# A change to a kernel

A Trainium2 kernel in Tile. Each change is traced through the code before it is run; then its result is given, and at the end why.

## The inputs

From the reference program:

~~~python
D_MODEL = 1024
BATCH = 1
SEQ = 256
DEPTH = 1
A_HEADS = 8
A_KV_HEADS = 2
A_HEAD_DIM = 64
IDX_HEADS = 8
IDX_DIM = 64
TOPK_MAX = 256
B_HEADS = 8
B_HEAD_DIM = 64
A_WIDTH = A_HEADS * A_HEAD_DIM
B_WIDTH = B_HEADS * B_HEAD_DIM
MIX_WIDTH = A_WIDTH + B_WIDTH
A_KV_WIDTH = A_KV_HEADS * A_HEAD_DIM
IDX_Q_WIDTH = IDX_HEADS * IDX_DIM
IN_SPLITS = (A_WIDTH, A_KV_WIDTH, A_KV_WIDTH, IDX_Q_WIDTH, IDX_DIM, IDX_HEADS,
             B_WIDTH, B_WIDTH, B_WIDTH, B_HEADS)
IN_COLS = sum(IN_SPLITS)
Q_BLOCK = 128
N_GROUPS = 4
EXPERTS_PER_GROUP = 8
N_EXPERTS = N_GROUPS * EXPERTS_PER_GROUP
TOPK_EXPERT = 2
D_FF_EXPERT = D_MODEL // 4
N_MOD = 6
EPS = 1e-6
HG_HEADS = 4
HG_KDIM = 128
HG_VDIM = 128
HG_WIDTH = HG_HEADS * HG_KDIM
CHUNK = 32
LRU_WIDTH = 512
LRU_BLOCKS = 8
LRU_BLOCK_DIM = LRU_WIDTH // LRU_BLOCKS
CONV_WIDTH = 4
LRU_C = 8.0
D_MIX = HG_WIDTH + LRU_WIDTH
D_IN = 4 * HG_WIDTH + 2 * LRU_WIDTH
D_FF = -(-8 * D_MODEL // (3 * 256)) * 256
def setup_inputs(seed=0):
    out = dict(first_inputs(seed))
    for name, value in second_inputs(seed + 1).items():
        if name != "x":
            out[name + "_2"] = value
    return out
def setup_inputs(seed=0):
    import zlib
    import numpy as np
    out = dict(_drawn_inputs(seed))
    spreads = {}
    factors = {'g_mix': 2.753,
     'g_out_a': 8.0,
     'g_out_b': 8.0,
     'g_ffn': 7.174,
     'b_group': 8.0,
     'b_router': 8.0,
     'g_final': 15.637,
     'mix_norm_w_2': 3.579,
     'hg_norm_w_2': 24.143,
     'lru_ba_2': 55.975,
     'lru_bx_2': 40.81,
     'ffn_norm_w_2': 13.013,
     'final_norm_w_2': 7.468,
     'conv_b_2': 5.985}
    for name, (base, spread) in spreads.items():
        noise = np.random.default_rng([zlib.crc32(name.encode()), seed]).standard_normal(out[name].shape)
        drawn = base * np.exp(spread * noise) if base else spread * noise
        out[name] = __import__('jax').numpy.asarray(drawn.astype(out[name].dtype))
    for name, factor in factors.items():
        out[name] = (out[name] * factor).astype(out[name].dtype)
    return out
~~~

## The kernel

This version passes the check below. Parts that the changes do not touch are left out, as marked.

~~~python
from contextlib import ExitStack
import concourse.bass as bass
import concourse.tile as tile
from concourse import mybir
from concourse._compat import with_exitstack
FT = mybir.dt.float32
FR = mybir.dt.float32r
BF = mybir.dt.bfloat16
I32 = mybir.dt.int32
AF = mybir.ActivationFunctionType
OP = mybir.AluOpType
AX = mybir.AxisListType
PSUM = bass.MemoryType.PSUM
T = 256
D = 1024
EPS = 1e-6
NEG = -(2.0 ** 100)
GONE = -3.0e38
SLOTS = 32
NEXP = 32
YF = 2
RAW1 = 11
HALVES = ((0, 512), (512, 512))
LAST = ((0,512),(512,384),(896,128))
RING = [1, 1, 2, 2, 1, 1, 1, 1, 1, 2, 1, 1, 2, 2, 1, 1, 3, 3, 3, 3, 3, 3]
@with_exitstack
def tile_block(ctx: ExitStack, tc: tile.TileContext, A, out):
    nc = tc.nc
    pe, act, dve, pool = nc.tensor, nc.scalar, nc.vector, nc.gpsimd
    def dram(name, off, ap):
        a = A[name]
        return bass.AP(tensor=a.tensor, offset=a.offset + off, ap=ap)
    const = ctx.enter_context(tc.tile_pool(name="const", bufs=1))
# ... lines 34 to 41 stand in the diff
        n = 1
        for s in shape:
            n *= s
        t = raw.tile([128, RAW], FT, name=name, tag="raw")
        v = t[:, :n]
        if len(shape) == 2:
            v = v.rearrange("p (a b) -> p a b", a=shape[0])
        for i, s_ in enumerate(src):
            n = shape[0] // len(src)
            tc.keep_in_program_order(nc.sync.dma_start(v[:, n * i:n * i + n] if len(src) > 1 else v, s_))
        for _ in range(2):
            if trickle:
                dst, src_ = trickle.pop(0)
                tc.keep_in_program_order(nc.sync.dma_start(dst, src_))
        return v
    def load_cols(name, dname, width, c0, n, j0, nj):
        return load(name, (nj, n), dram(dname, j0 * width + c0,
                                        [[8 * width, 128], [width, nj], [1, n]]))
    holding = []
    def held(ins):
        if holding:
            tc.keep_in_program_order(ins)
        return ins
    def f32(ap):
        return ap.bitcast(FT)
    def hilo(hi, lo, src, eng=dve):
        held(act.activation(hi, src, AF.Copy))
        held(eng.tensor_tensor(lo, src, f32(hi), op=OP.subtract))
    def split(src, name, n, eng=dve):
        hi = spl.tile([128, 1024], FR, name=name + "h", tag="hi")[:, :n]
        lo = spl.tile([128, 1024], FR, name=name + "l", tag="lo")[:, :n]
        hilo(hi, lo, src, eng)
        return hi, lo
    def held_pe(ins):
        if len(holding) > 1:
            tc.keep_in_program_order(ins)
    def mm(o, lhsT, rhs, start, stop):
        ins = pe.matmul(o, lhsT, rhs, start=start, stop=stop, skip_group_check=True)
        held_pe(ins)
        return ins.ins
    def warm(n):
        if n:
            p = bank([128, 128], "p_warm")
            for _ in range(n):
                tc.keep_in_program_order(
                    pe.matmul(p, ident, ones, start=True, stop=True, skip_group_check=True))
    def mm3(o, lh, rh, start, stop):
        mm(o, lh[0], rh[0], start, False)
        mm(o, lh[0], rh[1], False, False)
        mm(o, lh[1], rh[0], False, stop)
    c8 = const.tile([128, 8], FT, name="c8")
    act.dma_start(c8, dram("c", 0, [[8, 128], [1, 8]]))
    bcol = const.tile([128, 6, 8], FT, name="bcol")
    act.dma_start(bcol, dram("b_ada", 0, [[8, 128], [D, 6], [1, 8]]))
    gcol = const.tile([128, 2, 8], FT, name="gcol")
    act.dma_start(gcol[:, 0], dram("g_mix", 0, [[8, 128], [1, 8]]))
    wada = {}
    def ada_piece(v):
        w = wada.setdefault(v, [])
        q = len(w)
        w.append(load(f"wada{v}_{q}", (2, D), dram("w_ada", 2 * q * 6 * D + v * D,
                                                   [[8 * 6 * D, 128], [6 * D, 2], [1, D]])))
    WIN = 2896
    def win_load(c0, n):
        return [load_cols(f"win{c0}_{k}", "w_in", WIN, c0, n, 4 * k, 4) for k in range(2)]
    xt = const.tile([128, 2, D], FT, name="xt")
    modrow = const.tile([128, 2, D], FT, name="modrow")
    pool.memset(modrow, 0.0)
    p2 = ExitStack()
    pr2 = ExitStack()
    raw2 = pr2.enter_context(tc.tile_pool(name="raw2", bufs=RING.count(2)))
    p1 = ExitStack()
    a1 = p1.enter_context(tc.tile_pool(name="a1", bufs=1, side="right"))
    spl = p1.enter_context(tc.tile_pool(name="spl1", bufs=3, side="right"))
    a0 = p1.enter_context(tc.tile_pool(name="a0", bufs=1, side="right"))
    iqT = a1.tile([128, 4, T], FT, name="iqT", tag="iq")
    bqT = a1.tile([128, 4, T], FT, name="bqT", tag="bq")
    hTh = raw2.tile([128, 8, T], FR, name="hTh", tag="raw2")
    hTl = raw2.tile([128, 8, T], FR, name="hTl", tag="raw2")
    bkv = raw2.tile([128, 2, 4, T], FT, name="bkv", tag="raw2")
# ... lines 122 to 125 left out
    for _ in range(4):
        ada_piece(0)
    tc.keep_in_program_order(nc.sync.dma_start(xt, dram("x", 0, [[D, 128], [128 * D, 2], [1, D]])))
    for _ in range(4):
        ada_piece(1)
    def small_load(dst, src):
        trickle.append((dst, src))
# ... lines 133 to 169 left out
    for name in 'bq bq bk 2 2 bk bv bv 3 aq kv 2 2 3 3 aq 3 4 4 4 4 5 5 5 5'.split():
        if name == "kv":
            w_kv = load_cols("wkv", "w_in", WIN, 512, 256, 0, 8)
        elif name in COLS:
            c0, n = COLS[name]
            k = len(later[name])
            later[name].append(load_cols(f"win{c0}_{k}", "w_in", WIN, c0, n, 4 * k, 4))
# ... lines 177 to 179 left out
    def wob_load():
        for i in range(2):
            wo.append(load(f"wob{i}", (2, D), dram("w_out", (512 + 256 * i) * D,
                                                  [[D, 128], [128 * D, 2], [1, D]])))
    ORDER = [[4 * q + c for c in range(4)] for q in range(NEXP // 4)]
    loads = [(e, k) for u in ORDER for k in "gud" for e in u]
    W, last = {}, []
    def load_experts(n):
        for _ in range(n):
            if not loads:
                return
            i = len(W)
            e, k = loads.pop(0)
            name = {"g": "w_gate", "u": "w_up", "d": "w_down"}[k]
            shape = (2, D) if k == "d" else (8, 256)
            n = RING[i % len(RING)]
            pool_, tag = (raw, "raw") if n == 1 else (raw2, "raw2") if n == 2 else (raw3, "raw3")
            t = pool_.tile([128, RAW], FT, name=f"e{k}", tag=tag)
            v = t.rearrange("p (a b) -> p a b", a=shape[0])
            if k == "d" and e in ORDER[-1]:
                last.append((v, name, e))
                if len(last) == 4:
                    for o, w in LAST:
                        for v_, n_, e_ in last:
                            tc.keep_in_program_order(
                                nc.sync.dma_start(v_[:, :, o:o + w],
                                                  dram(n_, e_ * D * 256 + o, [[2048, 128], [D, 2], [1, w]])))
            else:
                tc.keep_in_program_order(
                    nc.sync.dma_start(v, dram(name, e * D * 256, [[2048, 128], [shape[1], shape[0]], [1, shape[1]]])))
            W[e, k] = v
    def woa_load():
        for i in range(2):
# ... lines 213 to 218 left out
            wo.append(v)
# ... lines 220 to 270 left out
    dve.tensor_copy(csr, cs[:, :, None].to_broadcast([128, 8, 32]))
# ... lines 272 to 306 left out
    def gate_row_end():
        m = modrow[:, 1]
        b = [bank([128, 512], "p_row") for _ in range(2)]
# ... lines 310 to 319 left out
    def rstd_of(ssq, n, name, post=None):
        t = small.tile(list(ssq.shape), FT, name=name + "s", tag="ns")
        held(act.activation(t, ssq, AF.Sqrt, bias=epsc[:, 0:1], scale=1.0 / n))
        r = post if post is not None else small.tile(list(ssq.shape), FT, name=name + "r", tag="nr")
# ... lines 324 to 332 left out
    def transposes(src, by_column=False):
        out_ = [bank([128, 2, T], "p_tr") for _ in range(4)]
# ... lines 335 to 356 left out
    for _ in g0:
# ... lines 358 to 362 left out
    xTb = [bank([128, 2, T], "p_tr") for _ in range(4)]
# ... lines 364 to 366 left out
    for _ in g1:
# ... lines 368 to 387 left out
    def proj_fm(w, dst, scale, perm=False):
        banks = []
        for jp in range(4):
# ... lines 391 to 401 left out
            def prod(hi, lo, jp=jp):
                if jp == 0:
                    banks.extend(bank([128, 2, T], "p_w") for _ in range(2))
# ... lines 405 to 427 left out
    def proj_bv():
        pvb = []
        for jp in range(4):
# ... lines 431 to 433 left out
            def prod(hi, lo, jp=jp):
                if jp == 0:
                    pvb.extend(bank([128, 512], "p_bv") for _ in range(2))
# ... lines 437 to 446 left out
    def proj_kv():
        pk = []
        for jq in range(2):
            def cut(jq=jq):
                return split(w_kv[:, 4 * jq:4 * jq + 4, :].rearrange("p a b -> p (a b)"), "wkv", 1024)
            def prod(hi, lo, jq=jq):
                if jq == 0:
                    pk.append(bank([128, 2, T], "p_akv"))
# ... lines 455 to 463 left out
    def turn_x(t):
        b = [bank([128, 4, 128], "p_tr") for _ in range(2)]
# ... lines 466 to 476 left out
    def proj_out(part_, oh, ol, rs):
        acc, kept = [], []
        for r in range(4):
            def cut(r=r):
                return split(wo[2 * part_ + r // 2][:, r % 2], "wo", 1024)
            def prod(hi, lo, r=r):
                if r == 0:
                    acc.extend([bank([128, 512], "p_wo") for _ in range(2)] for _ in range(2))
                kept.append((hi, lo))
# ... lines 486 to 495 left out
                if part_ and r == 3:
                    holding.extend([True, True])
                for r_, t in first_half_first(r, 4):
                    ts = slice(t * 128, t * 128 + 128)
                    hi, lo = kept[r_]
                    for half in range(2):
                        hs = slice(half * 512, half * 512 + 512)
                        mm3(acc[t][half], (oh[:, r_, ts], ol[:, r_, ts]), (hi[:, hs], lo[:, hs]), r_ == 0, r_ == 3)
                        if part_ and r == r_ == 3:
                            if t == 0:
                                add(t, half)
                            elif half == 0:
                                trb.append(turn_x(0))
                if r == 3:
                    if part_:
                        del holding[:]
                        add_outs.append(add)
# ... lines 513 to 517 left out
    def forget():
# ... lines 519 to 528 left out
        dve.tensor_tensor(z, iw[:, :, 8:16], p[:, None, :].to_broadcast([128, 2, 8]), op=OP.add)
# ... lines 530 to 540 left out
        dve.tensor_tensor_scan(cum, ones[0:8, 0:1].to_broadcast([8, T]), p, 0.0, op0=OP.mult, op1=OP.add)
# ... lines 542 to 553 left out
    def indexer(t):
# ... lines 555 to 562 left out
        banks = [bank([128, hpb, n], "p_dot") for _ in range(nb)]
# ... lines 564 to 592 left out
    def attn(kind, t):
# ... lines 594 to 602 left out
        banks = [bank([128, hpb, n], "p_sc") for _ in range(nb)]
# ... lines 604 to 620 left out
        P = prob1 if t else a0.tile([128, 8, n], FT, name=kind + "P", tag="P0")
# ... lines 622 to 625 left out
        for i, b in enumerate(banks):
# ... lines 627 to 634 left out
            for k in range(hpb):
                h = i * hpb + k
                act.activation(P[:, h], b[:, k], AF.Exp, bias=bias[:, h:h + 1], accum_out=sm[:, h:h + 1])
            if t == 0 or i % 2:
                yield
        for g in range(2):
            g4 = slice(4 * g, 4 * g + 4)
            dve.reciprocal(rc[:, g4], sm[:, g4])
            dve.tensor_tensor(P[:, g4], P[:, g4], rc[:, g4, None].to_broadcast([128, 4, n]), op=OP.mult)
            yield
        PT = a1.tile([128, t + 1, 8, 128], FT, name=kind + "PT", tag="PT", bufs=1)
        for g in range(2):
            for kb in range(t + 1):
                b = bank([128, 4, 128], "p_pt")
                for i in range(4):
                    pe.transpose(b[:, i], P[:, 4 * g + i, kb * 128:kb * 128 + 128], ident)
# ... lines 651 to 672 left out
        dve.tensor_tensor(ov, po, g_[:, :, None].to_broadcast([128, 4, 128]), op=OP.mult)
# ... lines 674 to 687 left out
    def tick(n):
        for gens, todo in ((late, pace[0]), (row5, pace[1])):
            while gens and todo:
# ... lines 691 to 693 left out
                except StopIteration:
                    gens.pop(0)
        for _ in range(n):
            while side:
                g = side.pop(0)
# ... lines 699 to 704 left out
    def main(steps, n):
        for cut, prod in steps:
            r = cut()
            pend.append(lambda r=r, prod=prod: prod(*r))
            if len(pend) > ahead[0]:
                pend.pop(0)()
                tick(n)
    def flush():
        while pend:
            pend.pop(0)()
    st = proj_fm(w_iq, iqT, 1.0)
# ... lines 716 to 718 left out
    pend.append(lambda: m0(*r0_))
    def loads1():
        wob_load()
        woa_load()
        load_experts(len(RING) - RING.count(3))
# ... lines 724 to 729 left out
    def rstd_b():
        oa.extend([a1.tile([128, 4, T], FR, name="oaT", tag="iq"), a1.tile([128, 4, T], FR, name="oaL", tag="bq")])
# ... lines 732 to 736 left out
    def router_weights():
# ... lines 738 to 741 left out
        dve.tensor_tensor(wr, wr, af[:, :, None].to_broadcast([128, 8, 36]), op=OP.mult)
# ... lines 743 to 745 left out
        dve.tensor_copy(rbb, rb.to_broadcast([36, 128]))
# ... lines 747 to 752 left out
    work = {"i": st, "k": proj_ik(), "q": proj_fm(w_bq, bqT, 0.125), "b": proj_fm(w_bk, bkT, 1.0), "v": proj_bv(),
# ... lines 754 to 756 left out
            "H": gate_out(), "T": turn_rows(), "W": loads1(), "R": rstd_b(), "S": rstd_a(),
# ... lines 758 to 770 left out
    assert all(next(g, None) is None for g in work.values())
# ... lines 772 to 774 left out
    rbr = const_["rbr"]
    p1.close()
    m1 = p2.enter_context(tc.tile_pool(name="m1", bufs=1, side="right", reuse_waits="tile"))
    raw3 = p2.enter_context(tc.tile_pool(name="raw3", bufs=RING.count(3), side="right", reuse_waits="tile"))
    load_experts(RING.count(3))
    xn2 = m1.tile([128, 2, D], FT, name="xn2")
    lg = m1.tile([128, 2, 36], FT, name="lg")
    le32 = m1.tile([128, 2, NEXP], FT, name="le32", tag="le32")
    iota1 = m1.tile([128, 2 * SLOTS], FT, name="iota1")
    pool.iota(iota1, pattern=[[1, 2 * SLOTS]], base=1, channel_multiplier=0,
              allow_small_or_imprecise_dtypes=True)
    gone = m1.tile([128, 2, NEXP], FT, name="gone", tag="gone")
    selb = m1.tile([128, 2, NEXP], BF, name="selb")
    pos1 = m1.tile([128, 2, NEXP], FT, name="pos1")
    rs2 = m1.tile([128, 2], FT, name="rs2")
    ss2 = m1.tile([128, 2, 2], FT, name="ss2")
    q2 = m1.tile([128, 2], FT, name="q2")
    gmx = m1.tile([128, 2], FT, name="gmx")
    gsel = m1.tile([128, 2, 2, 4], FT, name="gsel")
    gfi = m1.tile([128, 2], FT, name="gfi")
    top = m1.tile([128, 2, 8], FT, name="top")
    xg = m1.tile([128, 8, 128], FT, name="xg")
    XG = [xg[:, 0:4], xg[:, 4:8]]
    xh = [XG,
          [m1.tile([128, 4, 128], FT, name="h2", tag="yf", bufs=YF) for _ in range(2)]]
    hot = [m1.tile([128, 2, 4, SLOTS], FT, name=f"hot{i}") for i in range(2)]
    P0 = hot[0]
    pos_ = bank([128, 2, NEXP], "p_pos")
    halves = [slice(0, 512), slice(512, 1024)]
    lgb = [None, None]
    def square(t, half):
        held(act.activation(xn2[:, t, halves[half]], xt[:, t, halves[half]], AF.Square,
                            accum_out=ss2[:, t, half:half + 1]))
    def rstd(t, step):
        if step == 0:
            held(dve.tensor_scalar(q2[:, t:t + 1], ss2[:, t, 0:1], 1.0 / D, EPS, op0=OP.mult, op1=OP.add))
            held(act.activation(ss2[:, t, 1:2], ss2[:, t, 1:2], AF.Sqrt, bias=q2[:, t:t + 1], scale=1.0 / D))
        else:
            held(dve.reciprocal(rs2[:, t:t + 1], ss2[:, t, 1:2]))
    xnj = xn2.rearrange("p t (j n) -> p t j n", j=8)
    def normed(t):
        held(act.activation(xnj[:, t], xt[:, t].rearrange("p (n j) -> p j n", j=8), AF.Copy,
                            scale=rs2[:, t:t + 1]))
    def turned(t, half):
        if half:
            held(act.activation(xh[t][1], trb[t][1], AF.Copy))
        else:
            held(dve.tensor_copy(xh[t][0], trb[t][0]))
    def logits(t):
        lgb[t] = bank([128, 36], "p_lg")
        for j in range(8):
            mm(lgb[t], xh[t][j // 4][:, j % 4], wr[:, j], j == 0, j == 7)
    def groups(t):
        l_ = lg[:, t]
        m_, f_, c_, d_ = gmx[:, t:t + 1], gfi[:, t:t + 1], gsel[:, t, 0], gsel[:, t, 1]
        held(dve.scalar_tensor_tensor(l_, lgb[t], rs2[:, t:t + 1], rbr, op0=OP.mult, op1=OP.add))
        held(dve.tensor_reduce(m_, l_[:, 0:4], axis=AX.X, op=OP.max))
        held(dve.scalar_tensor_tensor(c_, l_[:, 0:4], m_, rev, op0=OP.is_equal, op1=OP.mult))
        held(dve.tensor_reduce(f_, c_, axis=AX.X, op=OP.max))
        held(dve.tensor_scalar(d_, c_, f_, -2.0e38, op0=OP.not_equal, op1=OP.mult))
    def experts(t):
        held(dve.tensor_tensor(le32[:, t].rearrange("p (g e) -> p g e", g=4),
                               lg[:, t, 4:36].rearrange("p (g e) -> p g e", g=4),
                               gsel[:, t, 1, :, None].to_broadcast([128, 4, 8]), op=OP.add))
        held(dve.max(top[:, t], le32[:, t]))
        held(dve.tensor_copy(top2[:, t, 0:2], top[:, t, 0:2]))
        held(dve.match_replace(gone[:, t], top2[:, t], le32[:, t], GONE))
        held(dve.tensor_scalar(selb[:, t], gone[:, t], GONE, None, op0=OP.is_equal))
    def rank(t):
        if t:
            mm(pos_[:, 1], oneb, selb[:, 0], False, False)
        mm(pos_[:, t], trib, selb[:, t], t == 0, True)
    def places(t):
        held(dve.scalar_tensor_tensor(pos1[:, t], pos_[:, t], 1.0, selb[:, t], op0=OP.add, op1=OP.mult))
        held(dve.tensor_tensor(P0[:, t], iota1[:, None, 0:SLOTS].to_broadcast([128, 4, SLOTS]),
                               pos1[:, t, 0:4, None].to_broadcast([128, 4, SLOTS]), op=OP.is_equal))
    PP = {0: P0.rearrange("p t e s -> p t (e s)")}
    xgb = [bank([128, 4, 128], "p_xg") for _ in range(2)]
    def gather_t(t, js):
        for j in js:
# ... lines 855 to 861 stand in the diff
    rstd(0, 0)
    rstd(0, 1)
    add_out(1, 0)
    turned(0, 0)
    turned(0, 1)
    normed(0)
    add_out(1, 1)
    logits(0)
    trb.append(turn_x(1))
    square(1, 0)
    square(1, 1)
    rstd(1, 0)
    groups(0)
    turned(1, 0)
    turned(1, 1)
    rstd(1, 1)
    normed(1)
    warm(1)
    experts(0)
    logits(1)
    rank(0)
    warm(2)
    places(0)
    gather_t(0, range(6))
    groups(1)
    experts(1)
    rank(1)
    gather_t(0, range(6, 8))
    places(1)
    gather_t(1, range(8))
# ... lines 892 to 906 stand in the diff
                j = 4 * jq + jj
                if jj % 2:
                    held(act.activation(to[jq][:, jj], b[:, jj], AF.Identity, bias=bf_[:, j:j + 1],
                                        scale=af[:, j:j + 1]))
                else:
                    held(dve.tensor_scalar(to[jq][:, jj], b[:, jj], af[:, j:j + 1], bf_[:, j:j + 1],
                                           op0=OP.mult, op1=OP.add))
    gather(0, xgb)
    del holding[:]
    p = bank([128, NEXP], "p_cnt")
    mm(p, oneb, selb[:, 0], True, False)
    mm(p, oneb, selb[:, 1], False, True)
    counts = m1.tile([128, 2, NEXP], FT, name="counts", tag="gone")[:, 0]
    dve.tensor_copy(counts, p)
    nv = m1.tile([128, 2, 2], FT, name="nv")
    dve.tensor_scalar(nv[:, 0], gmx, -1.0, None, op0=OP.mult)
    dve.tensor_scalar(nv[:, 1], top[:, :, 0], -1.0, None, op0=OP.mult)
    pg = m1.tile([128, 2], FT, name="pg")
    w1 = m1.tile([128, 2], FT, name="w1")
    comb = le32
    for t in range(2):
        act.activation(gsel[:, t, 0], lg[:, t, 0:4], AF.Exp, bias=nv[:, 0, t:t + 1], accum_out=pg[:, t:t + 1])
        act.activation(w1[:, t:t + 1], top[:, t, 1:2], AF.Exp, bias=nv[:, 1, t:t + 1])
        act.activation(comb[:, t], le32[:, t], AF.Exp, bias=nv[:, 1, t:t + 1])
    dve.tensor_scalar(w1, w1, 1.0, None, op0=OP.add)
    dve.tensor_tensor(w1, w1, pg, op=OP.mult)
    dve.reciprocal(w1, w1)
    for t in range(2):
        dve.scalar_tensor_tensor(comb[:, t], comb[:, t], w1[:, t:t + 1], selb[:, t], op0=OP.mult, op1=OP.mult)
    nu = len(ORDER)
    REST = 6
    top1 = m1.tile([128, nu + 2], FT, name="top1")
    dve.tensor_reduce(top1[:, 0:nu], counts.rearrange("p (u e) -> p u e", u=nu), axis=AX.X, op=OP.max)
    dve.tensor_tensor(top1[:, nu:nu + 1], top1[:, 0:1], top1[:, nu - 1:nu], op=OP.max)
    dve.tensor_scalar(top1[:, nu:nu + 1], top1[:, nu:nu + 1], float(SLOTS), None, op0=OP.add)
    dve.tensor_reduce(top1[:, nu + 1:nu + 2], top1[:, 1:nu + 1], axis=AX.X, op=OP.max)
    dve.scalar_tensor_tensor(top1[:, REST:REST + 1], top1[:, nu + 1:nu + 2], -float(SLOTS), top1[:, REST:REST + 1],
                             op0=OP.add, op1=OP.max)
    cnti = m1.tile([128, nu + 2], I32, name="cnti")
    dve.tensor_copy(cnti, top1)
    class Unit:
        pass
    def gate_up(st, k):
        if k == "g":
            st.b = bank([128, 512], "p_gu")
        o = 0 if k == "g" else 256
# ... lines 953 to 962 stand in the diff
        for t in range(2):
            mm(b[:st.n, t], P[:, t], ident, t == 0, t == 1)
        st.PT = m1.tile([128, 2, 128], FT, name="PTs", tag="PTs", bufs=2)
        act.activation(st.PT[:st.n], b[:st.n], AF.Copy)
        b = bank([128, 1], "p_cs")
        for t in range(2):
            for c, e in enumerate(st.es):
                s0 = SLOTS * c
                mm(b[SLOTS * c:SLOTS * c + SLOTS], P[:, t, s0:s0 + SLOTS], comb[:, t, e:e + 1], t == 0, t == 1)
        st.cs = m1.tile([128, 1], FT, name="cslot", bufs=2)
# ... lines 973 to 981 stand in the diff
        for f in range(2):
            pe.transpose(b[:, f, :st.n], st.s[:st.n, f::2], ident[:st.n, :st.n])
        st.aT = m1.tile([128, 2, 128], FT, name="aT", tag="aT", bufs=2)
        act.activation(st.aT[:, :, :st.n], b[:, :, :st.n], AF.Copy)
    def down(st, pieces=HALVES):
        for o, w in pieces:
            hs = slice(o, o + w)
            b = bank([128, 512], "p_dn")[:, :w]
            for f in range(2):
                for c, e in enumerate(st.es):
                    cs_ = slice(SLOTS * c, SLOTS * c + SLOTS)
                    mm(b[cs_], st.aT[:, f, cs_], W[e, "d"][:, f, hs], f == 0, f == 1)
            yf = m1.tile([128, 512], FT, name="yf", tag="yf", bufs=YF)[:st.n, :w]
            held(dve.scalar_tensor_tensor(yf, b[:st.n], st.cs[:st.n], modrow[:st.n, 1, hs], op0=OP.mult, op1=OP.mult))
            st.y[o] = yf
    def scatter(st, pieces=HALVES):
        for o, w in pieces:
            for t in range(2):
                hs = slice(o, o + w)
                b = bank([128, 512], "p_sc")[:, :w]
                mm(b, st.PT[:st.n, t], st.y[o], True, True)
                held(dve.tensor_add(xt[:, t, hs], xt[:, t, hs], b))
    def fallback():
        rv = nc.values_load(cnti[0:1, nu + 1:nu + 2])
        with tc.If(rv > 2 * SLOTS):
            over = m1.tile([128, 2, NEXP], FT, name="over", tag="gone")
            for cap, es in ((1, slice(0, 4)), (2, slice(4, NEXP - 4)), (1, slice(NEXP - 4, NEXP))):
                dve.scalar_tensor_tensor(over[:, :, es], pos1[:, :, es], float(cap * SLOTS), comb[:, :, es],
                                         op0=OP.is_gt, op1=OP.mult)
            def quarter(name, e, i, n):
                w = m1.tile([128, 512], FT, name="f_w", tag="yf", bufs=YF).rearrange("p (a b) -> p a b", b=n)
                pool.dma_start(w, dram(name, e * D * 256 + i * 512, [[2048, 128], [n, 512 // n], [1, n]]))
                return w
            for t in range(2):
                banks = [bank([128, 4, 128], "p_tr") for _ in range(2)]
                for j in range(8):
                    pe.transpose(banks[j // 4][:, j % 4], xnj[:, t, j], ident)
                h2f = xg
                for j in range(8):
                    dve.tensor_scalar(h2f[:, j], banks[j // 4][:, j % 4], af[:, j:j + 1], bf_[:, j:j + 1],
                                      op0=OP.mult, op1=OP.add)
                for e in range(NEXP):
                    b = bank([128, 512], "f_gu")
                    for name, o in (("w_gate", 0), ("w_up", 256)):
                        for i in range(4):
                            w = quarter(name, e, i, 256)
                            for jj in range(2):
                                j = 2 * i + jj
                                mm(b[:, o:o + 256], h2f[:, j], w[:, jj], j == 0 and o == 0, j == 7)
                    s_ = m1.tile([128, 512], FT, name="f_s", tag="yf", bufs=YF)[:, :256]
                    act.activation(s_, b[:, 0:256], AF.Silu)
                    dve.scalar_tensor_tensor(s_, s_, over[:, t, e:e + 1], b[:, 256:512], op0=OP.mult, op1=OP.mult)
                    p = bank([128, 2, 128], "f_t")
                    for f in range(2):
                        pe.transpose(p[:, f], s_[:, f::2], ident)
                    aT = m1.tile([128, 2, 128], FT, name="f_a", tag="aT", bufs=2)
                    act.activation(aT, p, AF.Copy)
                    p = [bank([128, 512], "f_d") for _ in range(2)]
                    for f in range(2):
                        for half in range(2):
                            w = quarter("w_down", e, 2 * f + half, 512)
                            mm(p[half], aT[:, f], w[:, 0], f == 0, f == 1)
                    for half in range(2):
                        hs = slice(half * 512, half * 512 + 512)
# ... lines 1046 to 1052 stand in the diff
            tc.keep_in_program_order(
                pool.dma_start(modrow[0:1, i, s], dram(n, 512 * half, [[D, 1], [1, 512]])))
            yield
            p = bank([128, 512], "p_row")
            mm(p, ones[0:1, :], modrow[0:1, i, s], True, True)
            act.activation(modrow[:, i, s], p, AF.Copy)
            yield
    def constants2():
        lb0, lb1 = col("hg_lb_2", 0, 4), col("hg_lb_2", 4, 4)
        lm = small.tile([128, 4], FT, name="lm")
        dve.tensor_tensor(lm, lb0, lb1, op=OP.max)
        le = small.tile([128, 2, 4], FT, name="le")
        dve.tensor_tensor(le[:, 0], lb0, lm, op=OP.subtract)
        dve.tensor_tensor(le[:, 1], lb1, lm, op=OP.subtract)
        act.activation(le, le, AF.Exp)
        dve.tensor_tensor(lm, le[:, 0], le[:, 1], op=OP.add)
        dve.reciprocal(lm, lm)
        lb = const.tile([128, 4], FT, name="lb")
        dve.tensor_tensor(lb, le[:, 0], lm, op=OP.mult)
        oml = const.tile([128, 4], FT, name="oml")
        dve.tensor_scalar(oml, lb, -1.0, 1.0, op0=OP.mult, op1=OP.add)
        la_ = col("lru_a_2", 0, 4)
        ax = small.tile([128, 4], FT, name="ax")
        dve.scalar_tensor_tensor(ax, la_, -1.0, la_, op0=OP.mult, op1=OP.min)
        act.activation(ax, ax, AF.Exp)
        zz = small.tile([128, 4], FT, name="zz")
        dve.tensor_scalar(zz, ax, 2.0, None, op0=OP.add)
        dve.reciprocal(zz, zz)
        dve.tensor_tensor(zz, zz, ax, op=OP.mult)
        z2 = small.tile([128, 4], FT, name="z2")
        dve.tensor_tensor(z2, zz, zz, op=OP.mult)
        ser = small.tile([128, 4], FT, name="ser")
        dve.tensor_scalar(ser, z2, 1.0 / 17, 1.0 / 15, op0=OP.mult, op1=OP.add)
        for k in (13, 11, 9, 7, 5, 3, 1):
            dve.tensor_tensor(ser, ser, z2, op=OP.mult)
            dve.tensor_scalar(ser, ser, 1.0 / k, None, op0=OP.add)
        dve.scalar_tensor_tensor(ser, ser, 2.0, zz, op0=OP.mult, op1=OP.mult)
        neg_a = small.tile([128, 4], FT, name="neg_a")
        dve.tensor_scalar(neg_a, la_, -1.0, 0.0, op0=OP.mult, op1=OP.max)
        dve.tensor_tensor(ser, ser, neg_a, op=OP.add)
        sp8 = const.tile([128, 4], FT, name="sp8")
        dve.tensor_scalar(sp8, ser, 8.0, None, op0=OP.mult)
# ... lines 1095 to 1107 stand in the diff
            x.xg = [m1.tile([128, 4, 128], FT, name="x2", tag="yf", bufs=YF) for _ in range(2)]
            gather(x.u, to=x.xg)
            gate_up(x, "g")
            gate_up(x, "u")
            silu(x)
            slots(x)
            turn(x)
            down(x)
# ... lines 1116 to 1121 stand in the diff
    units = []
    for u, es in enumerate(ORDER):
        st = Unit()
        st.u, st.es, st.n, st.y = u, es, SLOTS * len(es), {}
        st.xg = XG
# ... lines 1127 to 1141 stand in the diff
            del holding[:]
# ... lines 1143 to 1150 stand in the diff
            scatter(st)
        if k == 0:
            gr = modrow[0:24, 0, 0:128]
            for i, n in enumerate(("g_final", "mix_norm_w_2", "ffn_norm_w_2")):
                pool.dma_start(gr[8 * i:8 * i + 8], dram(n, 0, [[128, 8], [1, 128]]))
        if k == 2:
            lb, oml, sp8 = constants2()
            p = bank([128, 24], "p_gg")
            pe.transpose(p, gr, ident[:24, :24])
            gcols = const.tile([128, 24], FT, name="gcols")
            dve.tensor_copy(gcols, p)
            gg = const.tile([128, 8], FT, name="gg")
            dve.tensor_mul(gg, gcols[:, 0:8], gcols[:, 8:16])
            nr = norm_row(0, "g_final")
        if 2 <= k <= 5:
            next(nr)
    pr2.close()
    spl = ctx.enter_context(tc.tile_pool(name="spl3", bufs=3, reuse_waits="tile"))
    xp = ctx.enter_context(tc.tile_pool(name="xp", bufs=2, reuse_waits="tile"))
    s2s = small.tile([128, 2], FT, name="s2s")
    s1s = small.tile([128, 2], FT, name="s1s")
    q = const.tile([128, 2], FT, name="q")
    r12 = const.tile([128, 2], FT, name="r12")
    Xh = xp.tile([128, 8, T], FR, name="Xh", tag="X")
    Xl = xp.tile([128, 8, T], FR, name="Xl", tag="X")
    tc.keep_in_program_order(act.activation(small.tile([128, 1], FT, name="nt"), epsc[:, 0:1], AF.Sqrt))
    def features(src, js, g):
        for j0 in js[::2]:
            n = min(2, js[-1] + 1 - j0)
            p = bank([128, 2, T], "p_tr")
            for t in range(2):
                for j in range(j0, j0 + n):
                    held_pe(pe.transpose(p[:, j - j0, t * 128:t * 128 + 128], src[:, t, 128 * j:128 * j + 128], ident))
            for j in range(j0, j0 + n):
                held(act.activation(Xh[:, j], p[:, j - j0], AF.Copy, scale=g[:, j:j + 1]))
                held(dve.scalar_tensor_tensor(Xl[:, j], p[:, j - j0], g[:, j:j + 1], f32(Xh[:, j]),
                                              op0=OP.mult, op1=OP.subtract))
    def w2_load(c0):
        w = []
        for k in range(2):
            n = 2 if c0 == 512 and k == 0 else 1
            src = [dram("w_in_2", (4 * k + 4 * i // n) * 128 * 3072 + c0,
                        [[3072, 128], [128 * 3072, 4 // n], [1, 512]]) for i in range(n)]
            w.append(load(f"w2_{c0}_{k}", (4, 512), *src))
        return w
    w_f, w_q, w_x, w_v, w_lg, w_g = [w2_load(c0) for c0 in (512, 0, 2048, 1024, 2560, 1536)]
    def w2_split(w, jp, eng=dve):
        return split(w[jp // 2][:, 2 * (jp % 2):2 * (jp % 2) + 2, :].rearrange("p a b -> p (a b)"),
                     "w2", 1024, eng)
    def fm2(w, done, on_pool=()):
        banks = []
        for jp in range(4):
            def prod(hi, lo, jp=jp):
                if jp == 0:
                    banks.extend(bank([128, 2, T], "p_w2") for _ in range(2))
                for jj in range(2):
                    for m in range(4):
                        j = 2 * jp + jj
                        s = slice(jj * 512 + m * 128, jj * 512 + m * 128 + 128)
                        mm3(banks[m // 2][:, m % 2], (hi[:, s], lo[:, s]), (Xh[:, j], Xl[:, j]),
                            j == 0 and m % 2 == 0, j == 7)
                if jp == 3:
                    done(banks)
            yield lambda jp=jp: w2_split(w, jp, pool if jp in on_pool else dve), prod
    st = fm2(w_f, lambda b: fbanks.extend(b), (0,1,))
    fbanks = []
    steps, cuts = [], []
    holding.append(True)
    holding.append(True)
    down(units[-1], LAST[0:1])
    down(units[-1], LAST[1:2])
    scatter(units[-1], LAST[0:1])
    steps.append(next(st))
    cuts.append(steps[-1][0]())
    down(units[-1], LAST[2:3])
    scatter(units[-1], LAST[1:2])
    features(xt, range(LAST[0][0] // 128, sum(LAST[0]) // 128), gg)
    steps[0][1](*cuts[0])
    scatter(units[-1], LAST[2:3])
    p2.close()
# ... lines 1231 to 1236 left out
    for fg in range(11):
        src = [[2 * DFF, 128], [128 * 2 * DFF, 8], [1, 256]]
        wffn.append((load(f"wgt{fg}", (8, 256), dram("w_gate_up_2", 256 * fg, src)),
                     load(f"wup{fg}", (8, 256), dram("w_gate_up_2", DFF + 256 * fg, src)),
                     load(f"wdn{fg}", (2, D), dram("w_down_2", 256 * fg * D, [[D, 128], [128 * D, 2], [1, D]]))))
    def tm2(w, done, on_pool=()):
        banks = []
        for jp in range(4):
            def prod(hi, lo, jp=jp):
                if jp == 0:
                    banks.extend(bank([128, 512], "p_w2") for _ in range(2))
# ... lines 1248 to 1265 left out
    def scaled2(o, p):
        dve.tensor_tensor(o, p, rB2[:, None, :].to_broadcast([128, 2, T]), op=OP.mult)
# ... lines 1268 to 1273 left out
    def decay():
# ... lines 1275 to 1295 left out
        dve.tensor_tensor(ks.rearrange("p h (c s) -> p (h c) s", s=32),
                          b3[:, :, 31:32].to_broadcast([128, 32, 32]), b3, op=OP.subtract)
# ... lines 1298 to 1304 left out
    def after_q(banks):
        qd = h4("qd")
        HG["qd"] = qd
        for b in range(2):
            scaled2(qd[:, 2 * b:2 * b + 2], banks[b])
            act.activation(qd[:, 2 * b:2 * b + 2], qd[:, 2 * b:2 * b + 2], AF.Silu)
# ... lines 1311 to 1315 left out
    def chunks():
# ... lines 1317 to 1320 left out
        for t in range(2):
# ... lines 1322 to 1329 left out
            dve.tensor_tensor(scT[:, t], b, maskm[:, None, :].to_broadcast([128, 4, 128]), op=OP.mult)
# ... lines 1331 to 1349 left out
    def lru():
# ... lines 1351 to 1360 left out
        for w_, bn in ((bd[0], "lru_ba_2"), (bd[1], "lru_bx_2")):
# ... lines 1362 to 1368 left out
            gates.append(g_)
# ... lines 1370 to 1405 left out
    def after_g(banks):
        sg2 = HG["sg"] = hb("sg2").rearrange("p h t -> p (h t)")[:, :1024].rearrange("p (t v) -> p t v", t=2)
        for t in range(2):
            act.activation(sg2[:, t], banks[t], AF.Silu, scale=r12[:, t:t + 1])
# ... lines 1410 to 1444 left out
    def out2():
# ... lines 1446 to 1458 left out
        for n_, c in enumerate((4, 5, 6, 7, 0, 1, 2, 3)):
            def prod(hi, lo, n_=n_, c=c):
                if n_ == 0:
                    acc.extend([bank([128, 512], "p_acc") for _ in range(2)] for _ in range(2))
                kept.append((c, hi, lo))
# ... lines 1464 to 1474 left out
    def gate_up2(fg):
        banks = []
        n_ = 0
        for jq in range(2):
            for k in range(2):
                def prod(hi, lo, jq=jq, k=k, n_=n_):
                    if n_ == 0:
                        banks.extend(bank([128, 2, T], "p_gu") for _ in range(2))
# ... lines 1483 to 1488 left out
                    if n_ == 3:
                        for fi in range(2):
                            sl = b1.tile([128, T], FT, name="sl2", tag="sl2", bufs=2)
                            dve.tensor_tensor(sl, banks[fi][:, 0], rB5, op=OP.mult)
                            act.activation(sl, sl, AF.Silu)
# ... lines 1494 to 1501 left out
    def down2(fg):
        for fi in range(2):
            def prod(hi, lo, fi=fi):
                f = 2 * fg + fi
                if f == 0:
                    acc2.extend([bank([128, 512], "p_acc") for _ in range(2)] for _ in range(2))
                kept2.append((hi, lo))
# ... lines 1509 to 1546 left out
    holding.pop()
    holding.pop()
# ... lines 1549 to 1556 left out
    def blocks():
        for n in ("lru_wa_2", "lru_wx_2"):
# ... lines 1559 to 1563 left out
            bd.append(b)
# ... lines 1565 to 1577 left out
    assert all(next(g, None) is None for g in work.values())
# ... lines 1579 to 1592 left out
    st = gate_up2(0)
# ... lines 1594 to 1596 left out
    holding.append(True)
    features(xt, range(0, 4), g5)
    pend.append(lambda: m0(*r0_))
    main([next(st)], 0)
    features(xt, range(4, 8), g5)
    holding.pop()
    side.append(stats5())
# ... lines 1604 to 1627 left out
        held(act.activation(r, r, AF.Sqrt, bias=q[:, t:t + 1], scale=1.0 / D))
# ... lines 1629 to 1637 left out
    holding.append(True)
# ... lines 1639 to 1660 left out
def kernel(**inputs):
# ... lines 1662 to 1667 left out
    for name in _INS:
        a = np.ascontiguousarray(inputs[name])
        arrays[f"in_{name}_dram"] = a
        A[name] = nc.dram_tensor(f"in_{name}_dram", a.shape, mybir.dt.from_np(a.dtype),
# ... lines 1672 to 1677 left out
~~~

## The check

Each version is built for the chip and then run in the instruction-level simulator with its race detector on. The run must end, and the outputs must be finite and agree with the reference within bounds. A version can fail by a data race, a semaphore race, a deadlock, NaN or inf, wrong values, a read of memory that it has not written, or a refusal by the build. The simulator fills memory that was never written with NaN and refuses most reads of bytes that still belong to an earlier tile. Tile gives a tile its slot at its first write; tiles of one tag take their slots in the order in which the code first writes them, while other ready work may be reordered; a deadlock over slots is found when the kernel is built. The race detector takes semaphore waits and drains, with what follows from them, as order. Queue order serves between TensorE's matmuls and transposes, except in the row-tile case below; on another engine it does not order a compute instruction's write after an earlier compute instruction's read, whatever the distance. It also counts as data races, when nothing orders them, two engines on one PSUM bank and 32-partition quadrant, reads included; two matmuls from different row tiles of one tiling mode into one bank and quadrant; and two Pool instructions in which different Q7 cores both read or both write the same 16 partitions, the cores being counted from each operand's start partition. A wait on an engine's compute instruction covers its earlier compute instructions. Most reads of SBUF or PSUM bytes last written under another tensor's name are refused, padding included.

## Change 1, to the kernel above

~~~diff
--- before.py
+++ after.py
@@ -34,8 +34,15 @@
     raw = ctx.enter_context(tc.tile_pool(name="raw", bufs=RAW1))
     ps = ctx.enter_context(tc.tile_pool(name="ps", bufs=8, space=PSUM))
     small = ctx.enter_context(tc.tile_pool(name="small", bufs=2))
+    inner = []
     def bank(shape, name):
-        return ps.tile(shape, FT, name=name, tag="bank")
+        if not inner:
+            return ps.tile(shape, FT, name=name, tag="bank")
+        b = inner.pop(0)
+        inner.append(b)
+        if len(shape) == 2:
+            return b[:, :shape[1]]
+        return b[:, :shape[1] * shape[2]].rearrange("p (a b) -> p a b", a=shape[1])
     RAW = 2048
     trickle = []
     def load(name, shape, *src):
@@ -855,7 +862,8 @@
             mm(xgb[j // 4][:, j % 4], xnj[:, t, j], PP[0][:, t], t == 0 and j % 4 == 0, t == 1)
     def gather_mm(u, banks, t):
         for j in range(8):
-            mm(banks[j // 4][:, j % 4], xnj[:, t, j], PP[u][:, t], t == 0 and j % 4 == 0, t == 1)
+            ins = mm(banks[j // 4][:, j % 4], xnj[:, t, j], PP[u][:, t], t == 0 and j % 4 == 0, t == 1)
+        return ins
     holding += [True, True]
     square(0, 0)
     square(0, 1)
@@ -892,15 +900,15 @@
     def onehot(u, pos, slot):
         P = hot[(u + u // NEXP) % 2]
         for t in range(2):
-            ins = dve.tensor_tensor(P[:, t], slot[:, None, :].to_broadcast([128, 4, SLOTS]),
+            dve.tensor_tensor(P[:, t], slot[:, None, :].to_broadcast([128, 4, SLOTS]),
                               pos[:, t, :, None].to_broadcast([128, 4, SLOTS]), op=OP.is_equal)
         PP[u] = P.rearrange("p t e s -> p t (e s)")
-        return ins.ins
     def gather(u, banks=None, to=XG):
         if not banks:
             banks = [bank([128, 4, 128], "p_xg") for _ in range(2)]
-            for t in range(2):
-                gather_mm(u, banks, t)
+            ins = [gather_mm(u, banks, t) for t in range(2)]
+            if 0 < u < nu - 1:
+                fetch_ahead(u, ins[0])
         for jq in range(2):
             b = banks[jq]
             for jj in range(4):
@@ -953,10 +961,8 @@
         for j in range(8):
             for c, e in enumerate(st.es):
                 s0 = SLOTS * c
-                ins = mm(st.b[SLOTS * c:SLOTS * c + SLOTS, o:o + 256], st.xg[j // 4][:, j % 4, s0:s0 + SLOTS], W[e, k][:, j],
+                mm(st.b[SLOTS * c:SLOTS * c + SLOTS, o:o + 256], st.xg[j // 4][:, j % 4, s0:s0 + SLOTS], W[e, k][:, j],
                    j == 0 and o == 0, j == 7)
-                if k == "g" and j == 0:
-                    st.first = ins
     def slots(st):
         P = PP[st.u]
         b = bank([128, 2, 128], "p_pw")
@@ -973,9 +979,7 @@
         dve.tensor_copy(st.cs[:st.n], b[:st.n])
     def silu(st):
         st.s = m1.tile([128, 256], FT, name="sl", tag="sl")
-        ins = act.activation(st.s[:st.n], st.b[:st.n, 0:256], AF.Silu).ins
-        if st.u == REST - 1:
-            fetch_ahead(REST, ins)
+        act.activation(st.s[:st.n], st.b[:st.n, 0:256], AF.Silu)
         dve.tensor_tensor(st.s[:st.n], st.s[:st.n], st.b[:st.n, 256:512], op=OP.mult)
     def turn(st):
         b = bank([128, 2, 128], "p_at")
@@ -1046,7 +1050,6 @@
                         y_ = m1.tile([128, 512], FT, name="f_y", tag="yf", bufs=YF)
                         dve.tensor_mul(y_, p[half], modrow[:, 1, hs])
                         dve.tensor_add(xt[:, t, hs], xt[:, t, hs], y_)
-            gather(REST)
     def norm_row(i, n):
         for half in range(2):
             s = slice(half * 512, half * 512 + 512)
@@ -1095,13 +1098,12 @@
         return lb, oml, sp8
     def prepare(u):
         es = ORDER[u]
-        ins = onehot(u, pos1[:, :, es[0]:es[0] + 4], iota1[:, 0:SLOTS])
-        if u == REST:
-            fetch_ahead(u, ins)
+        onehot(u, pos1[:, :, es[0]:es[0] + 4], iota1[:, 0:SLOTS])
         gather(u)
     def branch(st):
         rv = nc.values_load(cnti[0:1, st.u:st.u + 1])
         with tc.If(rv > SLOTS, label=f"more{st.u}"):
+            inner.extend([ps.tile([128, 512], FT, name="p_in", tag="bank") for _ in range(7)])
             x = Unit()
             x.u, x.es, x.n, x.y = NEXP + st.u, st.es, st.n, {}
             onehot(x.u, pos1[:, :, st.es[0]:st.es[0] + 4], iota1[:, SLOTS:])
@@ -1116,6 +1118,7 @@
             scatter(x)
             if st.u == REST:
                 fallback()
+            del inner[:]
     def fetch_ahead(k, ins):
         with tc.issue_after(ins):
             tc.mark_branch_hint_location(f"more{k}", "LikelyTaken", [ins.engine])
@@ -1127,15 +1130,15 @@
         units.append(st)
     for k, st in enumerate(units):
         n = len(st.es)
-        if 0 < k < nu - 1:
-            branch(st)
         if k == 0:
             holding += [True, True]
         gate_up(st, "g")
-        if k < nu - 2:
-            fetch_ahead(k + 1, st.first)
-        load_experts(n)
+        if not 0 < k < nu - 1:
+            load_experts(n)
         gate_up(st, "u")
+        if 0 < k < nu - 1:
+            branch(st)
+            load_experts(n)
         load_experts(n)
         if k == 0:
             gate_row_end()
@@ -1143,8 +1146,8 @@
         silu(st)
         if k < nu - 1:
             prepare(k + 1)
+        turn(st)
         slots(st)
-        turn(st)
         if st is not units[-1]:
             down(st)
             load_experts(n)
~~~

### Trace

1. Hunks in order.
- `bank`: while `inner` is filled, returns a view of one of its tiles in rotation instead of a new "bank" tile.
- `gather_mm` returns its last matmul.
- `onehot` returns nothing.
- `gather`: calls `fetch_ahead(u, ins[0])` for `0 < u < nu - 1`.
- `gate_up` drops `st.first`.
- `silu` drops its hint.
- `fallback` drops `gather(REST)`.
- `prepare` drops its hint.
- `branch` declares 7 `p_in` tiles [128, 512] fp32, tag "bank", inside the `If`, and clears `inner` at the end.
- Unit loop: `branch(st)` moves behind `gate_up(st, "u")`; one `load_experts(n)` moves behind it; `turn` goes before `slots`.

2. PSUM slots at the branch. Pool `ps` has `bufs=8`. `st.b` is written by both `gate_up` calls before the `If` and read by `silu(st)` after it, so it holds one slot throughout. Do the seven inner tiles fit? 1 + 7 = 8. The `p_xg` banks of `prepare(k)` are read before `gate_up(st, "g")`, and the `p_dn` and `p_sc` banks of unit k-1 are read in `down` and `scatter`, all ahead of the block. The sum closes with no slot to spare. A view `b[:, :shape[1]*shape[2]]` has at most 512 columns, one bank.

3. Rotation in the branch, tiles numbered 0 to 6. `gather(x.u)`: 0, 1. `gate_up(x,"g")`: 2. `slots`: 3, 4. `turn`: 5. `down`: 6, 0. `scatter`: 1, 2, 3, 4. Is a tile reused while live? Tile 0 is reused after its gather contents were copied to `x.xg`; tile 2 is reused after `silu(x)` read it. Each reuse is a write to the same tile, ordered behind its readers by access tracking. Each first matmul has start set (`f == 0`, or `True, True`), and the Trainium skill, "PSUM — Partial Sum Buffer", states that this clears the bits of the bank on the quadrants written. The four column groups `b[cs_]` lie in different quadrants, each with its own start. In `fallback`, `banks` takes 5, 6 at `t` = 0; each expert takes four tiles, never more than two live. `banks` is fully copied to `h2f` before the expert loop. No live tile is overwritten.

4. Removal of `gather(REST)`. `fallback` overwrites `xg` through `h2f = xg`. Who reads `xg` afterwards? Unit 6 has now run both `gate_up` calls before the branch. `prepare(7)` rewrites all eight `j` of `XG` before unit 7 reads it. The removal is sound.

5. `hot` buffers. Unit k uses `hot[k % 2]`. The branch uses `u = 32 + k`, index `(33 + k) % 2`, the other buffer. `prepare(k + 1)` writes that other buffer after the branch, and `slots(st)` reads `PP[k]`, untouched. `slots` of unit k-1 read it earlier. Closed.

6. Hints. `prepare(k + 1)` calls `gather(k+1)`, which marks `more1` to `more6` before those branches are traced; `x.u >= 32` and `u = 7` are excluded, and `gather(0, xgb)` passes banks and skips the call. `mm` returns `ins.ins`, the form `fetch_ahead` took from `st.first`. Hints touch no data.

7. `turn` before `slots`. `turn` reads `st.s` and writes `aT`; `slots` reads `P` and `comb`, writes `PTs` and `cslot`. They share nothing, and `down` follows both. Tag `sl` has one buffer: `silu(x)` is written and read by `turn(x)` inside the block, before `silu(st)`.

8. Weight ring, numbering. `RING` has 22 entries: eleven 1s, five 2s, six 3s, matching `RAW1 = 11` and the `bufs` of `raw2`, `raw3`. Load i takes the pool of `RING[i % 22]`, so load i+22 is a full turn of the ring after load i in its tag. Unit u owns i = 12u to 12u+3 (g), +4 to +7 (u), +8 to +11 (d). 22 loads precede the loop.

9. Ring, old order. Unit k issued 22+12k.. after `gate_up "g"`, four at a time. Unit 0: 22-25 replace 0-3 (g0), 26-29 replace 4-7 (u0), 30-33 replace d0 after `down`. For unit 1 the branch came first and read g1, u1, d1 = 12 to 23, all loaded; then 34-37 replaced 12-15. Each load followed the last reader of the tile it displaced.

10. Ring, new order. Unit 0 keeps three calls: 22-25, 26-29, 30-33. Unit 1: `gate_up "g"` with no load, `gate_up "u"`, `branch` reading 12 to 23, then `load_experts(n)` 34-37 and the retained `load_experts(n)` 38-41, displacing 12-19, whose last reader is the branch. After `down`, 42-45 displace 20-23. Unit 3: 58-65 displace 36-43 (g3, u3), 66-69 displace 44-47. Unit 6: 94, 95 are the last loads; they complete `last` to four entries, so the DMAs for 92 to 95 (d7) are issued there. Unit 7's own calls return at `if not loads`. Is any load placed before the branch that needs its slot released by the branch? `if not 0 < k < nu - 1` removes exactly that one. Is d6 (80-83) loaded by branch 6? The count before unit 6 is 22+72 = 94, so yes. Tiles 92, 93 displace 70, 71 (d5) and 94, 95 displace 72, 73 (g6), all read by the time of those DMAs. No cycle.

11. Tag `yf`, `bufs=YF` = 2. Inside the branch `x.xg` takes both slots, read by `gate_up(x)`, then `down(x)` takes them again. Outside, the `yf` tiles of unit k-1 are read by `scatter` before the block; unit k writes none until `down(st)`. The move adds no live `yf` tile across the block.

12. Outer tile across the `If`. New: PSUM tile `st.b` is written before the block and read after. Can an inner tile land on its bank? `st.b` has a pending reader, so its slot is not free, and two live tiles never share a bank. The block is scheduled as a unit, so `silu(st)` reading `st.b` does not interleave with it, and its bank differs from every inner bank. When the branch is not taken, the `p_in` tiles are never written or read, and later "bank" tiles begin with start set. Inner reads cover written bytes only: `p_cs` reads column 0, `p_pw` and `p_at` 256 columns, all 128 partitions as `st.n` = 128.

13. Values. `xt` receives the branch's `scatter(x)` before the unit's own, as before. `modrow[:, 1]` is finished in unit 0. The arithmetic is unchanged.

14. Weighing. No step found a certain fault. The riskiest new access is the block's seven banks beside the live `st.b`, closed by `range(7)` against `bufs=8`; second is the ring, closed by `if not 0 < k < nu - 1`. The remaining risk is a slot deadlock or build refusal if one more bank is counted live at block entry. The forecast is a pass.

Verdict before the run: it passes the check (chance of passing: 72 in 100).

### Result

The version passed the check. It also gave the right result on a Trainium2 chip.

## Why change 1 passed

A near version deadlocked:

~~~text
DeadlockException: Deadlock detected!
Tile p_xg_2312 (needed by I-2307, BassTileConditionalBlock from kernel.py::1098) is waiting for a slot of tag 'bank' of pool 'ps' (bufs=8); only 1 of that tag's slots is held (by p_gu_2235), but this control-flow block can't start until as many are free as its body uses.
Tile ed_2461 (needed by I-2462, InstDMACopy from kernel.py::209) is waiting for a slot of tag 'raw2' of pool 'raw2' (bufs=5); all of that tag's slots are held by eg_1061, eg_1063, eg_2087, eg_2089, eu_2214.
If the tiles on a line above must be live at the same time, raise bufs= for their tag or give some of them another tag.
  line 1668, in kernel: with tile.TileContext(nc) as tc:
~~~

From that version to this one:

~~~diff
--- before.py
+++ after.py
@@ -35,6 +35,13 @@
     ps = ctx.enter_context(tc.tile_pool(name="ps", bufs=8, space=PSUM))
     small = ctx.enter_context(tc.tile_pool(name="small", bufs=2))
+    inner = []
     def bank(shape, name):
-        return ps.tile(shape, FT, name=name, tag="bank")
+        if not inner:
+            return ps.tile(shape, FT, name=name, tag="bank")
+        b = inner.pop(0)
+        inner.append(b)
+        if len(shape) == 2:
+            return b[:, :shape[1]]
+        return b[:, :shape[1] * shape[2]].rearrange("p (a b) -> p a b", a=shape[1])
     RAW = 2048
     trickle = []
@@ -1097,4 +1104,5 @@
         rv = nc.values_load(cnti[0:1, st.u:st.u + 1])
         with tc.If(rv > SLOTS, label=f"more{st.u}"):
+            inner.extend([ps.tile([128, 512], FT, name="p_in", tag="bank") for _ in range(7)])
             x = Unit()
             x.u, x.es, x.n, x.y = NEXP + st.u, st.es, st.n, {}
@@ -1111,4 +1119,5 @@
             if st.u == REST:
                 fallback()
+            del inner[:]
     def fetch_ahead(k, ins):
         with tc.issue_after(ins):
@@ -1138,6 +1147,6 @@
         if k < nu - 1:
             prepare(k + 1)
+        turn(st)
         slots(st)
-        turn(st)
         if st is not units[-1]:
             down(st)
~~~

The change moves `branch(st)` behind `gate_up(st, "u")`, so `st.b` (a `p_gu` tile) is written before the `If` and read by `silu(st)` after it. It holds one of the 8 "bank" slots across the block. The deciding rule comes from the near version's message, which says of the `If` block and its tag 'bank', with `p_gu_2235` held: "this control-flow block can't start until as many are free as its body uses".

In the near version each `bank()` call inside the block made a new tile. The body makes 12 such calls before `fallback`: gather 2, gate_up 1, slots 2, turn 1, down 2, scatter 4. With `p_gu_2235` holding one slot, 7 were free, too few, so the block could not get `p_xg_2312`. That slot is released only by `silu(st)`, which follows the block. The `raw2` line for `ed_2461` is likely a consequence of the stalled block. The earlier kernel ran the branch before `gate_up(st, "g")`, when `st.b` did not yet exist.

The line that keeps it right is `inner.extend([... "p_in" ... for _ in range(7)])`, with `bank` rotating through `inner`: the body uses 7 tiles, and 1 + 7 = 8 = `bufs`. Reuse in rotation is a rewrite of the same tile, ordered behind its readers, and each reuse begins with a start matmul or a transpose. `del inner[:]` restores normal allocation outside. Eight inner tiles: not run.

The trace in hindsight. Step 2 decided it: `st.b` plus seven `p_in` tiles against `bufs=8`.

Step 3 is false in "never more than two live": in `fallback`, `banks` and the first `f_gu` tile can be live together, three tiles on 5, 6, 0, and consecutive experts can overlap further. The finding stands, since a reuse comes seven allocations later and is ordered behind its readers.

Step 10's ring counts (34-41, 58-65, 94) recount correctly.

The pass settles the doubt of step 14: no further bank is held at block entry. Step 2's account of earlier banks leaves out those of `slots` and `turn`, `p_gg`, and the `p_row` banks of `norm_row` and `gate_row_end`; the readers of the last stand in left-out lines, and the build shows that none is held. Step 7's "They share nothing" holds for the data they write only: both read `ident` and both take "bank" slots, which does no harm, since `ident` is only read and each copies its banks out. Step 6 assumed the builder accepts the moved hints, which the build confirms.

To carry over. When a change moves a `tc.If` block past the write of a tile that is read after the block and not used in it, add the slots of that tag so held across the block to the number the body uses, and compare the sum with `bufs`.
